# A change to a kernel

A Trainium2 kernel in Tile. Each change is traced through the code before it is run; then its result is given, and at the end why.

## The inputs

From the reference program:

~~~python
D_MODEL = 1024
BATCH = 1
SEQ = 1024
DEPTH = 2
GRID_W = 64
CTX_LEN = 256
A_WIDTH = D_MODEL // 4
A_GROUPS = 4
A_GDIM = A_WIDTH // A_GROUPS
CHUNK = 128
B_HEAD_DIM = 64
B_HEADS = (D_MODEL // 2) // B_HEAD_DIM
B_KV_HEADS = B_HEADS // 4
B_WIDTH = B_HEADS * B_HEAD_DIM
WINDOW = 128
BLOCK = 128
C_V_DIM = 64
C_QK_DIM = C_V_DIM // 2
C_HEADS = (D_MODEL // 4) // C_V_DIM
C_WIDTH = C_HEADS * C_V_DIM
Q_BLOCK = 128
MIX_WIDTH = A_WIDTH + B_WIDTH + C_WIDTH
PROJ_SIZES = (2 * A_WIDTH, B_WIDTH, B_KV_HEADS * B_HEAD_DIM, B_KV_HEADS * B_HEAD_DIM,
              C_HEADS * 2 * C_QK_DIM, C_HEADS * 2 * C_QK_DIM, C_WIDTH)
PROJ_WIDTH = sum(PROJ_SIZES)
D_FF = 256 * ((8 * D_MODEL // 3 + 255) // 256)
CONV_W = 3
ROPE_BASE = 10000.0
EPS = 1e-6
kernel_name = 'hybrid_parallel_heads_diffusion_trunk'
_drawn_inputs = setup_inputs
def setup_inputs(seed: int = 0) -> dict:
    key = jax.random.key(seed)
    ks = jax.random.split(key, 24)
    nrm = jax.random.normal
    f32 = jnp.float32
    L = DEPTH
    D = D_MODEL
    return {
        'x': nrm(ks[0], (BATCH, SEQ, D), f32),
        'c': nrm(ks[1], (BATCH, D), f32),
        'ctx': nrm(ks[2], (BATCH, CTX_LEN, D), f32),
        'c_ctx': nrm(ks[3], (D,), f32),
        'w_ada': nrm(ks[4], (L, D, 6 * D), f32) * (0.25 * D ** -0.5),
        'b_ada': nrm(ks[5], (L, 6 * D), f32) * 0.01,
        'norm1_g': 1.0 + 0.02 * nrm(ks[6], (L, D), f32),
        'norm2_g': 1.0 + 0.02 * nrm(ks[7], (L, D), f32),
        'w_in': nrm(ks[8], (L, D, PROJ_WIDTH), f32) * D ** -0.5,
        'a_ws': nrm(ks[9], (L, A_GROUPS, CHUNK, CHUNK), f32) * CHUNK ** -0.5,
        'a_bs': 1.0 + 0.02 * nrm(ks[10], (L, A_GROUPS, CHUNK), f32),
        'b_qnorm': 1.0 + 0.02 * nrm(ks[11], (L, B_HEAD_DIM), f32),
        'b_knorm': 1.0 + 0.02 * nrm(ks[12], (L, B_HEAD_DIM), f32),
        'b_sink': 0.5 * nrm(ks[13], (L, B_HEADS), f32),
        'c_qnorm': 1.0 + 0.02 * nrm(ks[14], (L, C_QK_DIM), f32),
        'c_knorm': 1.0 + 0.02 * nrm(ks[15], (L, C_QK_DIM), f32),
        'c_lam': 0.1 * nrm(ks[16], (L, 4, C_QK_DIM), f32),
        'c_subln': 1.0 + 0.02 * nrm(ks[17], (L, C_V_DIM), f32),
        'w_out': nrm(ks[18], (L, MIX_WIDTH, D), f32) * MIX_WIDTH ** -0.5,
        'w_up': nrm(ks[19], (L, D, 2 * D_FF), f32) * D ** -0.5,
        'conv_w': nrm(ks[20], (L, CONV_W, 1, 2 * D_FF), f32) * CONV_W ** -0.5,
        'conv_b': 0.01 * nrm(ks[21], (L, 2 * D_FF), f32),
        'w_down': nrm(ks[22], (L, D_FF, D), f32) * D_FF ** -0.5,
    }
def setup_inputs(seed=0):
    import zlib
    import numpy as np
    out = dict(_drawn_inputs(seed))
    spreads = {}
    factors = {'ctx': 3.442,
     'c_ctx': 2.785,
     'b_ada': 4.085,
     'norm1_g': 8.0,
     'norm2_g': 8.0,
     'a_bs': 8.0,
     'b_qnorm': 8.0,
     'b_knorm': 8.0,
     'b_sink': 8.0,
     'c_qnorm': 8.0,
     'c_knorm': 8.0,
     'c_lam': 8.0,
     'c_subln': 64.0,
     'conv_b': 8.0}
    for name, (base, spread) in spreads.items():
        noise = np.random.default_rng([zlib.crc32(name.encode()), seed]).standard_normal(out[name].shape)
        drawn = base * np.exp(spread * noise) if base else spread * noise
        out[name] = __import__('jax').numpy.asarray(drawn.astype(out[name].dtype))
    for name, factor in factors.items():
        out[name] = (out[name] * factor).astype(out[name].dtype)
    return out
~~~

## The kernel

This version passes the check below. Parts that the changes do not touch are left out, as marked.

~~~python
import math
from contextlib import ExitStack
import numpy as np
import concourse.bass as bass
import concourse.tile as tile
from concourse import mybir
from concourse._compat import with_exitstack
F32 = mybir.dt.float32
F32R = mybir.dt.float32r
BF16 = mybir.dt.bfloat16
AF = mybir.ActivationFunctionType
ALU = mybir.AluOpType
AX = mybir.AxisListType
PSUM = bass.MemoryType.PSUM
DRAM = bass.MemoryType.DRAM
HK = (16, 13, 20, 12)
WD = ("dddd", "dddd", "dddd", "dddd")
NE = ("d", "d", "d", "d", "d")
AD = "mmmmd"
AN = "am"
NF = (4, 4, 4, 4, 3, 3)
NH = (14, 20)
P = 128
D = 1024
KT = D // P
SEQ = 1024
LC = 256
NT = SEQ + LC
NLT = SEQ // P
DEPTH = 2
DFF = 2816
NFF = DFF // P
EPS = 1e-6
NEG = -1.0e30
CK, BK, CQ, BQ = 0, 256, 384, 640
NQK = 1152
KEYS = {"ck": (CK, 256, 32), "bk": (BK, 128, 64), "cq": (CQ, 256, 32), "bq": (BQ, 512, 64)}
TERMS = ((0, 0), (0, 1), (1, 0))
@with_exitstack
def trunk(ctx: ExitStack, tc: tile.TileContext, a: dict):
    nc = tc.nc
    act, dve, pool, pe, sp = nc.scalar, nc.vector, nc.gpsimd, nc.tensor, nc.sync
    def mkpool(name, bufs, side="left", space=None):
        kw = {"space": space} if space is not None else {}
        return tc.alloc_tile_pool(name=name, bufs=bufs, side=side, reuse_waits="tile", **kw)
    const = ctx.enter_context(tc.tile_pool(name="const", bufs=1))
    dram = ctx.enter_context(tc.tile_pool(name="dram", bufs=1, space=DRAM))
    wr = ctx.enter_context(tc.tile_pool(name="wr", bufs=3))
    ws = ctx.enter_context(tc.tile_pool(name="ws", bufs=3))
    sm = ctx.enter_context(tc.tile_pool(name="sm", bufs=4))
    cst = const.tile([P, 2 * P + 8], F32, name="cst")
# ... lines 52 to 55 left out
    cbf = const.tile([P, 3 * P], BF16, name="cbf")
    ident_bf, mask_l, mask_u = cbf[:, 0:P], cbf[:, P:2 * P], cbf[:, 2 * P:3 * P]
    NR = 42
    cols = const.tile([P, NR], F32, name="cols")
    bcol = const.tile([P, DEPTH, 48], F32, name="bcol")
    mods = const.tile([P, DEPTH, 48, 2], F32, name="mods")
    amod = const.tile([P, DEPTH, 2, KT, 2], F32, name="amod")
    cw = const.tile([P, DEPTH, 4, 2 * NFF], F32, name="cw")
    bsh = const.tile([P, DEPTH, 4], F32, name="bsh")
    sg = const.tile([P, DEPTH], F32, name="sg")
    nsink = const.tile([P, DEPTH, 8], F32, name="nsink")
    nlam = const.tile([P, DEPTH], F32, name="nlam")
    cpad = const.tile([P, KT, 32], F32, name="cpad")
    four = const.tile([P, 32], F32, name="four")
    st = {"wd": 0}
    wb = {"zs": 4, "sq": 3, "kn": 3, "st": 2}
    xh = const.tile([P, KT], F32, name="xh")
    hal = const.tile([P, 2, KT, 2], F32R, name="hal")
    x_s = dram.tile([P, KT, NT], F32, name="x_s")
    qk_s = {(L, cb): dram.tile([2, n, NT], F32, name=f"qk_s{cb}{L}") for L in range(DEPTH)
            for cb, n in ((3, 256), (2, 384), (1, 512))}
    vb_s = [dram.tile([P, NT // P, P], F32, name=f"vb_s{L}") for L in range(DEPTH)]
    vc_s = [dram.tile([P, 4, NT // P, 64], F32, name=f"vc_s{L}") for L in range(DEPTH)]
    o_s = [dram.tile([2, D, NT], F32, name=f"o_s{L}") for L in range(DEPTH)]
    tab_s = {(L, k): dram.tile([NT, 2, KEYS[k][2]], F32, name=f"tab_{k}{L}") for L in range(DEPTH) for k in KEYS}
    E_ = {'p': pool, 'd': dve}
    def bcast_row(ap1, n):
        return ap1.rearrange("(o n) -> o n", o=1).to_broadcast([P, n])
    def sub(eng, lo, src, hi):
        eng.tensor_tensor(out=lo, in0=src, in1=hi.bitcast(F32), op=ALU.subtract)
    def wunit(src, nk, ncol, ws=ws, eng=dve):
        raw = wr.tile([P, nk, ncol], F32, tag="raw", name="raw")
        sp.dma_start(out=raw, in_=src.rearrange("(k p) c -> p k c", p=P))
        hl = ws.tile([P, 2, nk, ncol], F32R, tag="ws", name="wsp")
        act.activation(out=hl[:, 0], in_=raw, func=AF.Copy)
        if eng is pool and nk * ncol > 256:
            for k in range(nk):
                sub(eng, hl[:, 1, k], raw[:, k], hl[:, 0, k])
        else:
            sub(eng, hl[:, 1], raw, hl[:, 0])
        return hl
    def mm3(ps, w, h, nk, stat_w=True, first=True, last=True):
        for k in range(nk):
            for q, (i, j) in enumerate(TERMS):
                s = first and k == 0 and q == 0
                e = last and k == nk - 1 and q == 2
                if stat_w:
                    pe.matmul(ps, w(i, k), h(j, k), start=s, stop=e)
                else:
                    pe.matmul(ps, h(i, k), w(j, k), start=s, stop=e)
    def mod_chunk(L, ch, mkps, mkpt, ev, mkraw):
        ps = mkps()
        for q in range(4):
            raw = mkraw()
            sp.dma_start(out=raw, in_=a["w_ada"][L, q * 256:q * 256 + 256, ch * 512:ch * 512 + 512]
                         .rearrange("(k p) c -> p k c", p=P))
            for i in range(2):
# ... lines 113 to 116 left out
        for c in range(4):
            pe.transpose(pt[:, c * P:c * P + P], ev[:, c * P:c * P + P], ident)
        md = mods[:, L, ch * 4:ch * 4 + 4, :]
        dve.tensor_reduce(out=md, in_=pt.rearrange("p (c j s) -> p c s j", j=4, s=32)[:, :, 0:2, :], axis=AX.X,
                          op=ALU.add)
        dve.tensor_tensor(out=md, in0=md, in1=bcol[:, L, ch * 4:ch * 4 + 4].unsqueeze(2).to_broadcast([P, 4, 2]),
                          op=ALU.add)
    def mod_wide(L, ch, ns, mkraw, mkacc, mktr):
        acc = [mkacc() for _ in range(ns)]
        for j in range(4):
            raw = mkraw()
            sp.dma_start(out=raw, in_=a["w_ada"][L, j * 256:j * 256 + 256, ch * 512:ch * 512 + 512]
                         .rearrange("(k p) c -> p k c", p=P))
            for k in range(2):
                for s in range(ns):
                    c1 = cpad[:, 2 * j + k, s:s + 1]
                    if j == 0 and k == 0:
                        act.activation(out=acc[s], in_=raw[:, k], func=AF.Identity, scale=c1)
                    else:
                        pr = mktr()
                        act.activation(out=pr, in_=raw[:, k], func=AF.Identity, scale=c1)
                        pool.tensor_tensor(out=acc[s], in0=acc[s], in1=pr, op=ALU.add)
        for s in range(ns):
            tr = mktr()
            dve.transpose(tr, acc[s])
            dve.tensor_reduce(out=st["modr"][:, :, ch, :, s].rearrange("p b m -> p m b"),
                              in_=tr.rearrange("p (m b j) -> p m b j", b=4, j=32), axis=AX.X, op=ALU.add)
    def mod_sum(L, c0, c1, ns, mkps):
        ps = mkps()
        n = (c1 - c0) * 4 * ns
        for b in range(4):
            pe.matmul(ps[32 * b:32 * b + 32, 0:n], four, st["modr"][:, b, c0:c1, :, 0:ns].rearrange("p c m s -> p (c m) s"),
                      start=True, stop=True)
        dve.tensor_tensor(out=mods[:, L, 4 * c0:4 * c1, 0:ns], in0=ps[:, 0:n].rearrange("p (c s) -> p c s", s=ns),
                          in1=bcol[:, L, 4 * c0:4 * c1].unsqueeze(2).to_broadcast([P, 4 * (c1 - c0), ns]), op=ALU.add)
    def mod_scale(L, which):
        g = cols[:, 16 * L + 8 * which:16 * L + 8 * which + 8]
        c0 = 8 + 24 * which
        for s in range(2 - L * which):
            dve.scalar_tensor_tensor(out=amod[:, L, which, :, s], in0=mods[:, L, c0:c0 + 8, s], scalar=1.0,
                                     in1=g, op0=ALU.add, op1=ALU.mult)
    def norm_front(src, mkps, mkbig, f=None, ss=None):
        ms = sm.tile([P, 2], F32, tag="nms", name="nms")
        if ss is None:
            sq = mkbig()
            act.activation(out=sq, in_=src, func=AF.Square)
            red = sm.tile([P, P], F32, tag="red", name="red", bufs=1)
            for w_ in (4, 2):
                dve.tensor_tensor(out=sq[:, 0:w_], in0=sq[:, 0:w_], in1=sq[:, w_:2 * w_], op=ALU.add)
            dve.tensor_tensor(out=red, in0=sq[:, 0], in1=sq[:, 1], op=ALU.add)
            ps = mkps()
            pe.transpose(ps[:, 0:P], red, ident)
            ss = ms[:, 0:1]
            dve.tensor_reduce(out=ss, in_=ps[:, 0:P], axis=AX.X, op=ALU.add)
        dve.tensor_scalar(out=ms[:, 1:2], in0=ss, scalar1=1.0 / D, scalar2=EPS, op0=ALU.mult, op1=ALU.add)
        rs = sm.tile([P, 1], F32, tag="nrs", name="nrs")
        pool.tensor_tensor(out=rs, in0=ms[:, 1:2], in1=mhalf[:, 0:1], op=ALU.pow)
        dg = sm.tile([P, P], F32, tag="dg", name="dg", bufs=2)
        dve.tensor_scalar(out=dg, in0=ident, scalar1=rs, scalar2=None, op0=ALU.mult)
        bc = mkps()
        pe.matmul(bc[:, 0:P], ones, dg, start=True, stop=True)
        f = mkbig() if f is None else f
        dve.tensor_tensor(out=f, in0=src, in1=bc[:, 0:P].unsqueeze(1).to_broadcast([P, KT, P]), op=ALU.mult)
        return f
    def norm_back(L, which, f, s, hi, lo, eng=pool, add='a'):
        for k in range(KT):
            sc, sh = amod[:, L, which, k, s:s + 1], mods[:, L, 24 * which + k, s:s + 1]
            if add == 'd' or (add == 'm' and k % 2):
                dve.tensor_scalar(out=f[:, k], in0=f[:, k], scalar1=sc, scalar2=sh, op0=ALU.mult, op1=ALU.add)
            else:
                act.activation(out=f[:, k], in_=f[:, k], func=AF.Identity, scale=sc, bias=sh)
        act.activation(out=hi, in_=f, func=AF.Copy)
        sub(eng, lo, f, hi)
    def norm_tile(L, which, src, s, hi, lo, mkps, mkbig, f=None, ss=None, eng=pool, add='a'):
        norm_back(L, which, norm_front(src, mkps, mkbig, f, ss), s, hi, lo, eng, add)
    def setup_c(ini, ips):
        cc = ini.tile([16, P], F32, name="cc")
        sp.dma_start(out=cc[0:8], in_=a["c"][0].rearrange("(k p) -> k p", p=P))
        sp.dma_start(out=cc[8:16], in_=a["c_ctx"].rearrange("(k p) -> k p", p=P))
        pr = ips()
        pe.transpose(pr[:, :16], cc, ident[:16, :16])
        th = ini.tile([P, 2, 16], F32, name="th")
        dve.tensor_copy(th[:, 0], pr[:, :16])
        act.activation(out=th[:, 1], in_=th[:, 0], func=AF.Tanh, scale=0.5)
        dve.scalar_tensor_tensor(out=th[:, 1], in0=th[:, 1], scalar=1.0, in1=th[:, 0], op0=ALU.add, op1=ALU.mult)
        dve.memset(cpad, 0.0)
        dve.tensor_reduce(out=four, in_=ident.rearrange("p (a i) -> p i a", i=32), axis=AX.X, op=ALU.add)
        for s in range(2):
            dve.tensor_scalar(out=cpad[:, :, s], in0=th[:, 1, 8 * s:8 * s + 8], scalar1=0.5, scalar2=None,
                              op0=ALU.mult)
        brow = ini.tile([96, P], F32, name="brow")
        sp.dma_start(out=brow, in_=a["b_ada"].rearrange("l (m p) -> (l m) p", p=P))
        pb = ips()
        pe.transpose(pb[:, :96], brow, ident[:96, :96])
        dve.tensor_copy(bcol, pb[:, :96].rearrange("p (l m) -> p l m", l=2))
    def setup(ini, ips):
        rows = ini.tile([NR, P], F32, name="rows")
        for L in range(DEPTH):
            sp.dma_start(out=rows[16 * L:16 * L + 8], in_=a["norm1_g"][L].rearrange("(k p) -> k p", p=P))
            sp.dma_start(out=rows[16 * L + 8:16 * L + 16], in_=a["norm2_g"][L].rearrange("(k p) -> k p", p=P))
            sp.dma_start(out=rows[32 + 4 * L:36 + 4 * L], in_=a["a_bs"][L])
            for h in range(2):
                sp.dma_start(out=rows[40 + L:41 + L, 64 * h:64 * h + 64], in_=a["c_subln"][L:L + 1, :])
        pr = ips()
        pe.transpose(pr[:, :NR], rows, ident[:NR, :NR])
        dve.tensor_copy(cols, pr[:, :NR])
    def load_wst(L, p, tag, mkp):
        wsr = p.tile([P, 512], F32, tag=tag, name="wsr", bufs=wb["zs"])
        sp.dma_start(out=wsr.rearrange("p (g q) -> p g q", g=4), in_=a["a_ws"][L].rearrange("g p q -> p g q"))
        pw = mkp()
        for g in range(4):
            pe.transpose(pw[:, g * P:g * P + P], wsr[:, g * P:g * P + P], ident)
        wst = st["wst"] = p.tile([P, 4, P], F32, tag="wst", name="wst", bufs=1)
        dve.tensor_copy(wst, pw.rearrange("p (g q) -> p g q", g=4))
    def setup2(ini, L, mkp):
        if L == 0:
            mk = ini.tile([P, 3 * P], F32, name="mk")
            sp.dma_start(out=mk, in_=a["k_mask"])
            dve.tensor_copy(cbf, mk)
            dve.tensor_scalar(out=bsh, in0=cols[:, 32:40].rearrange("p (l g) -> p l g", l=2), scalar1=0.5,
                              scalar2=None, op0=ALU.mult)
        for nm, d in (("c", 32), ("b", 64)):
            base = ini.tile([P, 2, NT // P, d], F32, tag=f"base{nm}", name="tbase")
            sp.dma_start(out=base, in_=a[f"k_rope_{nm}"].rearrange("(i p) c d -> p c i d", p=P))
            for w in "kq":
                gt = ini.tile([P, 2, d], F32, tag="gt", name="gt", bufs=2)
                sp.dma_start(out=gt[:, 0], in_=bcast_row(a[f"{nm}_{w}norm"][L], d))
                if w == "q":
                    dve.tensor_scalar(out=gt[:, 0], in0=gt[:, 0], scalar1=float(d) ** -0.5, scalar2=None,
                                      op0=ALU.mult)
                gg = gt.rearrange("p c (a b f) -> p c a b f", a=2, b=2)
                for b in range(2):
                    dve.tensor_copy(gg[:, 1, :, b, :], gg[:, 0, :, 1 - b, :])
                tb = ini.tile([P, 2, NT // P, d], F32, tag="tb", name="tb")
                for c in range(2):
                    E_["dp"[L]].tensor_tensor(out=tb[:, c], in0=base[:, c],
                                       in1=gt[:, c].unsqueeze(1).to_broadcast([P, NT // P, d]), op=ALU.mult)
                for c in range(2):
                    sp.dma_start(out=tab_s[L, nm + w][:, c].rearrange("(i p) d -> p i d", p=P), in_=tb[:, c])
        li = 0.8 - 0.6 * math.exp(-0.3 * L)
        dve.tensor_scalar(out=sg[:, L:L + 1], in0=cols[:, 40 + L:41 + L], scalar1=1.0 - li, scalar2=None,
                          op0=ALU.mult)
        snk = ini.tile([P, 8], F32, tag="snk", name="snk")
        sp.dma_start(out=snk, in_=bcast_row(a["b_sink"][L], 8))
        dve.tensor_scalar(out=nsink[:, L, :], in0=snk, scalar1=-1.0, scalar2=None, op0=ALU.mult)
        lp = ini.tile([P, 4, 32], F32, tag="lp", name="lp")
        sp.dma_start(out=lp, in_=bcast_row(a["c_lam"][L].rearrange("m d -> (m d)"), 128)
                     .rearrange("p (m d) -> p m d", m=4))
        pd = ini.tile([P, 2, 32], F32, tag="pd", name="pd")
        dve.tensor_tensor(out=pd, in0=lp[:, 0:4:2, :], in1=lp[:, 1:4:2, :], op=ALU.mult)
        sd = ini.tile([P, 2], F32, tag="sd", name="sd")
        dve.tensor_reduce(out=sd, in_=pd, axis=AX.X, op=ALU.add)
        act.activation(out=sd, in_=sd, func=AF.Exp)
        dve.scalar_tensor_tensor(out=nlam[:, L:L + 1], in0=sd[:, 1:2], scalar=-li, in1=sd[:, 0:1],
                                 op0=ALU.add, op1=ALU.subtract)
    def setup3(ini, L, mkp):
        cr = ini.tile([2 * NFF, 4, P], F32, tag="cr", name="cr")
        for j in range(3):
            sp.dma_start(out=cr[:, j, :], in_=a["conv_w"][L, j, 0].rearrange("(f p) -> f p", p=P))
        sp.dma_start(out=cr[:, 3, :], in_=a["conv_b"][L].rearrange("(f p) -> f p", p=P))
        pc = mkp()
        for j in range(4):
            pe.transpose(pc[:, j * 44:j * 44 + 44], cr[:, j, :], ident[:44, :44])
        dve.tensor_copy(cw[:, L], pc[:, :176].rearrange("p (j f) -> p j f", j=4))
        dve.tensor_scalar(out=cw[:, L, :, NFF:], in0=cw[:, L, :, NFF:], scalar1=0.5, scalar2=None, op0=ALU.mult)
    def load_x(i, wk, mkps):
        src = a["x"][0, i * P:i * P + P, :] if i < NLT else a["ctx"][0, (i - NLT) * P:(i - NLT) * P + P, :]
        xin = wk.tile([P, D], F32, tag="xin", name="xin")
        sp.dma_start(out=xin, in_=src)
        xc = wk.tile([P, KT, P], F32, tag="xc", name="xc", bufs=3)
        sq = wk.tile([P, D], F32, tag="nb", name="nb")
        ss = sm.tile([P, 1], F32, tag="xss", name="xss")
        act.activation(out=sq, in_=xin, func=AF.Square, accum_out=ss)
        for g in range(2):
            px = mkps()
            for k in range(4):
                kk = 4 * g + k
                pe.transpose(px[:, k * P:k * P + P], xin[:, kk * P:kk * P + P], ident)
            if g:
                dve.tensor_copy(xc[:, 4:8], px.rearrange("p (k t) -> p k t", k=4))
            else:
                act.activation(out=xc[:, 0:4], in_=px.rearrange("p (k t) -> p k t", k=4), func=AF.Copy)
        sp.dma_start(out=x_s[:, :, i * P:i * P + P], in_=xc)
        return xc, ss
    def reload_x(i, wk):
        xc = wk.tile([P, KT, P], F32, tag="xc", name="xc", bufs=1)
        sp.dma_start(out=xc, in_=x_s[:, :, i * P:i * P + P])
        return xc
    def rms_rope(L, zap, key, ti, wk, kn):
        _, n, d = KEYS[key]
        ns = n // d
        tb = wk.tile([P, 2, 64], F32, tag="tab", name="tab", bufs=2)
        sp.dma_start(out=tb[:, :, :d], in_=tab_s[L, key][ti * P:ti * P + P])
        sq = wk.tile([P, 512], F32, tag="sq", name="sq", bufs=wb["sq"])
        act.activation(out=sq[:, :n], in_=zap, func=AF.Square)
        ss = sm.tile([P, 2, 8], F32, tag="ss", name="ss")
# ... lines 313 to 315 left out
        rs = sm.tile([P, 8], F32, tag="rs", name="rs")
# ... lines 317 to 319 left out
        r2 = wk.tile([P, 512], F32, tag="sq", name="r2", bufs=wb["sq"])
# ... lines 321 to 330 left out
    def to_scratch(src, nct, wk, mkps, store):
        tp = mkps()
        for c in range(nct):
            pe.transpose(tp[:, c * P:c * P + P], src[:, c * P:c * P + P], ident)
        st = wk.tile([P, 2 * 512], F32R, tag="st", name="st", bufs=wb["st"])
        n = nct * P
        act.activation(out=st[:, 0:n], in_=tp[:, :n], func=AF.Copy)
        sub(dve, st[:, n:2 * n], tp[:, :n], st[:, 0:n])
        store(st[:, 0:2 * n].bitcast(F32).rearrange("p (h c t) -> p h c t", h=2, t=P))
    def to_qk(src, nct, L, cb, ti, wk, mkps):
        dst = qk_s[L, cb][:, 0:nct * P, ti * P:ti * P + P]
        def store(st):
            if nct * P == qk_s[L, cb].shape[1]:
                sp.dma_start(out=dst.rearrange("h (c p) t -> p (h c) t", p=P), in_=st.rearrange("p h c t -> p (h c) t"))
            else:
                sp.dma_start(out=dst.rearrange("h p t -> p h t"), in_=st[:, :, 0])
        to_scratch(src, nct, wk, mkps, store)
    def inproj_w(L, cb, wx):
        return [wunit(a["w_in"][L, u * 256:u * 256 + 256, cb * 512:cb * 512 + 512], 2, 512, wx if u == 3 else ws,
                      eng=E_[WD[st["wd"]][u]]) for u in range(4)]
    def inproj(L, cb, tiles, hts, wk, wx, mkz, mkps, ws_=None):
        last = L == DEPTH - 1
        ws_ = ws_ or inproj_w(L, cb, wx)
        for i in tiles:
            kvonly = last and i >= NLT
            if kvonly and cb < 2:
                continue
            n = 256 if (kvonly and cb == 2) else 512
            zs = wk.tile([P, 512], F32, tag="zs", name="zs", bufs=wb["zs"])
            z = mkz()
            mm3(z[:, :n], lambda j, k: ws_[k // 2][:, j, k % 2, 0:n], lambda j, k: hts[i][:, j, k, :], KT, stat_w=False)
            act.activation(out=zs[:, :n], in_=z[:, :n], func=AF.Copy)
            z = zs
            if cb == 3:
                sp.dma_start(out=vc_s[L][:, :, i, :], in_=z[:, 256:512].rearrange("p (n d) -> p n d", d=64))
                ko = wk.tile([P, 512], F32, tag="kn", name="ko", bufs=wb["kn"])
                rms_rope(L, z[:, 0:256], "ck", i, wk, ko[:, 0:256])
                to_qk(ko, 2, L, 3, i, wk, mkps)
            elif cb == 2:
                sp.dma_start(out=vb_s[L][:, i, :], in_=z[:, 128:256])
                ko = wk.tile([P, 512], F32, tag="kn", name="ko", bufs=wb["kn"])
# ... lines 372 to 377 left out
            elif cb == 1:
                ko = wk.tile([P, 512], F32, tag="kn", name="kn", bufs=wb["kn"])
                rms_rope(L, z, "bq", i, wk, ko)
                to_qk(ko, 4, L, 1, i, wk, mkps)
            else:
                x2 = wk.tile([P, 512], F32, tag="sq", name="x2", bufs=wb["sq"])
# ... lines 384 to 389 left out
                sv_ = wk.tile([P, 512], F32, tag="kn", name="sv_", bufs=wb["kn"])
                act.activation(out=sv_[:, :256], in_=g[:, 256:512], func=AF.Square)
                ss = sm.tile([P, 2, 8], F32, tag="ss", name="ss")
# ... lines 393 to 396 left out
                rs = sm.tile([P, 8], F32, tag="rs", name="rs")
# ... lines 398 to 410 left out
                def store(st):
                    for h in range(2):
                        sp.dma_start(out=o_s[L][h, 0:256, i * P:i * P + P].rearrange("(c p) t -> p c t", p=P),
                                     in_=st[:, h])
                to_scratch(g, 2, wk, mkps, store)
        return ws_
    EW, KB = 642, 3
    def negmax(neg, s_ap, init, acc):
        dve.tensor_scalar(out=neg, in0=s_ap, scalar1=-1.0, scalar2=init, op0=ALU.mult, op1=ALU.min, accum_out=acc)
    def attend(units):
        units[0][0]()
        for i, (_, scores) in enumerate(units):
            if i + 1 < len(units):
                units[i + 1][0]()
            scores()
    def units_b(L, tiles, at, mkS, mkT, mkO):
# ... lines 427 to 436 left out
        def unit(g):
            u = {}
            def load():
                if g == 0:
                    V = both["V"] = at.tile([P, 6, P], F32, tag="V", name="Vb", bufs=1)
# ... lines 442 to 444 left out
                K = u["K"] = [at.tile([P, NT], F32R, tag="K", name="Kb", bufs=KB) for _ in range(2)]
# ... lines 446 to 451 left out
                qp = at.tile([P, 4, 2 * P], F32R, tag="q", name="qb", bufs=1)
# ... lines 453 to 458 left out
            def scores():
                K, q = u["K"], u["q"]
                u["dg"] = dgs = [at.tile([P, 4, P], F32, tag="dgb", name="dgb", bufs=2) for _ in tiles]
                lss = [sm.tile([P, 4], F32, tag="ls", name="ls") for _ in tiles]
                for hp in range(2):
                    pp = []
                    for ti, n in enumerate(tiles):
# ... lines 466 to 469 left out
                        pb = at.tile([P, 2, EW], F32, tag="e", name="pb", bufs=4)
# ... lines 471 to 473 left out
                        for j in range(2):
                            hd = 4 * g + 2 * hp + j
                            dve.tensor_copy(pb[:, j, nk:nk + 1], nsink[:, L, hd:hd + 1])
                            nms.append(sm.tile([P, 2], F32, tag="nm", name="nm"))
                        for j in range(2 if nw else 0):
                            hd = 4 * g + 2 * hp + j
                            lhs = q[ti][:, 2 * hp + j, :]
                            S = mkS()
# ... lines 482 to 489 left out
                        S = mkS()
# ... lines 491 to 509 left out
            def outputs(hp, pp):
                V = both["V"]
# ... lines 512 to 515 left out
                for kk in range(max(len(x_[1]) for x_ in info) + 1):
                    tis = [ti for ti in range(nq) if kk < len(info[ti][1])]
                    new = None
                    if tis:
# ... lines 520 to 524 left out
                        PT = at.tile([P, 512], F32, tag="PT", name="PT", bufs=3)
# ... lines 526 to 544 left out
                ob = at.tile([P, 512], F32, tag="PT", name="ob", bufs=3)
                act.activation(out=ob[:np_], in_=po[:np_], func=AF.Copy)
                dve.tensor_tensor(out=ob[:np_], in0=bc[:np_], in1=ob[:np_], op=ALU.mult)
                st = [at.tile([P, 512], F32R, tag="PT", name="stb", bufs=3) for _ in range(2)]
# ... lines 549 to 557 left out
    def units_c(L, hd, groups, at, mkS, mkT, mkO):
# ... lines 559 to 563 left out
        def unit(gi, tiles):
            nq = len(tiles)
            u = {}
            def load():
                if gi == 0:
                    K = head["K"] = [at.tile([P, NT], F32R, tag="K", name="Kc", bufs=KB) for _ in range(2)]
# ... lines 570 to 574 left out
                    V = head["V"] = at.tile([P, NT // P, 64], F32, tag="V", name="Vc", bufs=1)
                    sp.dma_start(out=V[:, :nkt], in_=vc_s[L][:, hd, k0 // P:])
                q = u["q"] = at.tile([P, 2, 2 * P], F32R, tag="qc", name="qc", bufs=2)
# ... lines 578 to 584 left out
            def scores():
                K, q = head["K"], u["q"]
                l1 = u["l1"] = sm.tile([P, 2, 2], F32, tag="l1", name="l1")
                Ps = []
                for ti in range(nq):
                    es = []
                    for m in range(2):
                        nm = sm.tile([P, 3], F32, tag="nmc", name="nmc")
                        e = at.tile([P, 2 * EW], F32, tag="e", name="ec", bufs=4)
                        acc = 3.0e38
                        for c, o in enumerate(range(0, nk, 512)):
                            w_ = min(512, nk - o)
                            S = mkS()
# ... lines 598 to 603 left out
                    rho = sm.tile([P, 2], F32, tag="rho", name="rho")
# ... lines 605 to 611 left out
            def outputs(Ps):
                V = head["V"]
# ... lines 614 to 616 left out
                def pv():
                    q0 = ready.pop(0)
                    nb = min(4, nkt - q0)
                    for b in range(nb):
                        for ti in range(nq):
                            pe.matmul(po[64 * ti:64 * ti + 64, 0:P], V[:, q0 + b, :],
                                      PTs[q0, ti][:, b * P:b * P + P],
                                      start=(q0 + b == 0), stop=(q0 + b == nkt - 1))
                    return nb * 233.0
                for q0, ti in todo:
# ... lines 627 to 630 left out
                    PT = PTs[q0, ti] = at.tile([P, 512], F32, tag="PT", name="PT", bufs=3)
# ... lines 632 to 639 left out
                on = at.tile([P, P], F32, tag="on", name="on")
                act.activation(out=on[:nr], in_=po[:nr, 0:P], func=AF.Copy)
                tail(on)
            def tail(on):
# ... lines 644 to 647 left out
                oq = at.tile([P, P], F32, tag="on", name="oq")
                act.activation(out=oq[:, :nr], in_=tq[:, :nr], func=AF.Copy)
                tq = oq
                o2 = at.tile([P, P], F32, tag="on", name="o2")
                act.activation(out=o2[:, :nr], in_=tq[:, :nr], func=AF.Square)
                ss = sm.tile([P, 2], F32, tag="css", name="css")
                dve.tensor_reduce(out=ss[:, :nq], in_=o2[:, :nr].rearrange("p (s d) -> p s d", d=64), axis=AX.X,
                                  op=ALU.add)
                rl = sm.tile([P, 2], F32, tag="rl", name="rl")
# ... lines 657 to 661 left out
                rs = sm.tile([P, 2], F32, tag="crs", name="crs")
                pool.tensor_tensor(out=rs[:, :nq], in0=ss[:, :nq], in1=mhalf[:, :nq], op=ALU.pow)
                dve.tensor_tensor(out=rs[:, :nq], in0=rs[:, :nq], in1=rl[:, :nq], op=ALU.mult)
                o3 = at.tile([P, P], F32, tag="on", name="o3")
# ... lines 666 to 670 left out
                st = at.tile([P, 2, P], F32R, tag="stc", name="stc", bufs=1)
# ... lines 672 to 679 left out
        return [unit(gi, t) for gi, t in enumerate(groups)]
    def attn_b(L, tiles, at, mkS, mkT, mkO):
        attend(units_b(L, tiles, at, mkS, mkT, mkO))
    def attn_c(L, hd, groups, at, mkS, mkT, mkO):
        attend(units_c(L, hd, groups, at, mkS, mkT, mkO))
    def prep_loads(L, G, p):
        wd = G["W"]
        xg = p.tile([P, KT, wd], F32, tag="xg", name="xg", bufs=1)
        oT = p.tile([P, 2, KT, wd], F32R, tag="h", name="oT", bufs=1)
        def load(k):
            for (xc, n, pieces) in G["op"]:
                for (tok, o, m, s) in pieces:
                    for h in range(2):
                        sp.dma_start(out=oT[:, h, k:k + 2, xc + o:xc + o + m].bitcast(F32),
                                     in_=o_s[L][h, k * P:k * P + 2 * P, tok:tok + m].rearrange("(c p) t -> p c t", p=P))
        return xg, oT, [lambda k=k: load(k) for k in range(0, KT, 2)]
    def prep(L, G, p, mp, pl=None, lo=dve):
        wd = G["W"]
        xg, oT, loads = pl or prep_loads(L, G, p)
        while loads:
            loads.pop(0)()
        if G["xh"]:
            dve.tensor_copy(xg[:, :, 0], xh)
        for (xc, n, pieces) in G["op"]:
            for ct in range(KT):
                w = wunit(a["w_out"][L][:, ct * P:ct * P + P], KT, P, eng=lo)
                ps = mkz()
                mm3(ps[:, :n], lambda j, k: w[:, j, k, :], lambda j, k: oT[:, j, k, xc:xc + n], KT)
                for (tok, o, m, s) in pieces:
                    xs = xg[:, ct, xc + o:xc + o + m]
                    sp.dma_start(out=xs, in_=x_s[:, ct, tok:tok + m])
                    dve.scalar_tensor_tensor(out=xs, in0=ps[:, o:o + m], scalar=mods[:, L, 16 + ct, s:s + 1], in1=xs,
                                             op0=ALU.mult, op1=ALU.add)
        hT = p.tile([P, 2, KT, wd], F32R, tag="h", name="h2", bufs=1)
        if G["xh"]:
            dve.tensor_copy(hT[:, :, :, 0:2], hal.bitcast(F32))
        big = lambda: mp.tile([P, KT, P], F32, name="nb", tag="nb", bufs=2)
        for i, (xc, hc, s) in enumerate(G["norm"]):
            norm_tile(L, 1, xg[:, :, xc:xc + P], s, hT[:, 0, :, hc:hc + P], hT[:, 1, :, hc:hc + P], mkU, big,
                      add=AN[L])
        def halo():
            if G["halo"] is not None:
                hc, xc = G["halo"]
                dve.tensor_copy(hal, hT[:, :, :, hc:hc + 2].bitcast(F32))
                dve.tensor_copy(xh, xg[:, :, xc])
        return xg, hT, halo
    GB = 5
    def mlp(L, G, xg, hT, halo, mp, hook=lambda f: None, lo=dve):
# ... lines 728 to 733 left out
        WM = N + (N & 1)
        def up(f):
            t2 = []
            for half in range(2):
# ... lines 738 to 741 left out
                t = mp.tile([P, N + (N & 1)], F32, tag=f"t{half}", name="t")
# ... lines 743 to 757 left out
            th = mp.tile([P, N + (N & 1)], F32, tag="th", name="th", bufs=1)
# ... lines 759 to 761 left out
            g = mp.tile([P, 2, WM], F32R, tag="g", name="g", bufs=GB)
# ... lines 763 to 790 left out
    def finish(L, G, xg, mp):
        if L < DEPTH - 1:
            for ct in range(KT):
                for (tok, xc, n) in G["out"]:
                    sp.dma_start(out=x_s[:, ct, tok:tok + n], in_=xg[:, ct, xc:xc + n])
            return
        for (tok, xc, n) in G["out"]:
            for o in range(0, n, P):
                m = min(P, n - o)
                ot = mp.tile([P, KT, P], F32, name="ot", tag="nb", bufs=2)
                for g in range(2):
                    px = mkT()
                    for k in range(4):
                        pe.transpose(px[:m, k * P:k * P + P], xg[:, 4 * g + k, xc + o:xc + o + m], ident)
                    if g:
                        dve.tensor_copy(ot[:m, 4:8], px[:m].rearrange("p (k t) -> p k t", k=4))
                    else:
                        act.activation(out=ot[:m, 0:4], in_=px[:m].rearrange("p (k t) -> p k t", k=4), func=AF.Copy)
                m16 = m - m % 16
                for r0, r1 in ((0, m16), (m16, m)):
                    if r1 > r0:
                        sp.dma_start(out=a["out"][0, tok + o + r0:tok + o + r1, :],
                                     in_=ot[r0:r1].rearrange("p k t -> p (k t)"))
# ... lines 814 to 823 left out
    G1 = [dict(id="a", xh=False, W=256, op=[(0, 256, [(0, 0, 256, 0)])], norm=[(0, 0, 0), (128, 128, 0)],
               halo=(254, 255), segs=[(0, 256, [(0, 256, 0, 255, 0, 0)])], out=[(0, 0, 255)]),
          dict(id="b", xh=True, W=386, op=[(1, 384, [(256, 0, 384, 0)])], norm=nrm(3), halo=(384, 384),
               segs=[(0, 386, [(0, 386, 1, 385, 0, 0)])], out=[(255, 0, 384)]),
          dict(id="c", xh=True, W=386, op=[(1, 384, [(640, 0, 384, 0)])], norm=nrm(3), halo=None,
               segs=[(0, 386, [(0, 386, 1, 386, 0, 0)])], out=[(639, 0, 385)])]
# ... lines 830 to 834 left out
    mkS = lambda: psS.tile([P, 512], F32, tag="S", name="S")
    mkT = lambda: psT.tile([P, 512], F32, tag="T", name="T", bufs=2)
    mkU = lambda: psT.tile([P, 512], F32, tag="U", name="U")
    mkO = lambda: psA.tile([P, 512], F32, tag="O", name="O")
    zc = [0, False]
    def mkz():
        zc[0] += 1
        if zc[1] and zc[0] % 2:
            return psS.tile([P, 512], F32, tag="S", name="zS")
        return psD.tile([P, 512], F32, tag="z", name="z")
    def wide(on):
        zc[1] = on
    def norms(L, tiles, hts, hp, nwk, mk, at=None, pre=None, eng='p', add='a'):
        if at is not None:
            big = lambda: at.tile([P, 2 * EW], F32, tag="e", name="nb", bufs=4)[:, :D].rearrange(
                "p (k t) -> p k t", t=P)
        else:
            big = lambda: nwk.tile([P, KT, P], F32, tag="nb", name="nb", bufs=2 - L)
        def load(i):
            if L == 0:
                return load_x(i, nwk, mk)
            if at is None:
                return reload_x(i, nwk), None
            xc = big()
            sp.dma_start(out=xc, in_=x_s[:, :, i * P:i * P + P])
            return xc, None
        ahead = 1 - L
        q = pre or [load(i) for i in tiles[:ahead]]
        ahead = 2 if pre else ahead
        for n, i in enumerate(tiles):
            q += [load(j) for j in tiles[len(q):n + ahead + 1]]
            xc, ss = q[n]
            h = hp.tile([P, 2, KT, P], F32R, tag="h", name="h")
            if ss != "done":
                norm_front(xc, mk, big, xc, ss)
            norm_back(L, 0, xc, int(i >= NLT), h[:, 0], h[:, 1], E_[eng[n % len(eng)]], add[n % len(add)])
            hts[i] = h
    nwk = mkpool("nwk0", 2, "left")
    ini2 = mkpool("ini2", 1, "left")
    wx = mkpool("wx0", 1, "right")
    ini = mkpool("ini", 1, "right")
    setup_c(ini, mkU)
    def modwide(L, ch, ns, p):
        mod_wide(L, ch, ns, lambda: p.tile([P, 2, 512], F32, tag="mraw", name="mraw", bufs=3),
                 lambda: p.tile([P, 512], F32, tag="mev", name="mev", bufs=2),
                 lambda: p.tile([P, 512], F32, tag="mtr", name="mtr", bufs=2))
    def modset(L, chs, evp, evt, rawp, rawt, rawb, mkps, mkpt):
        for ch in chs:
            mod_chunk(L, ch, mkps, mkpt, evp.tile([P, 512], F32, tag=evt, name="mev", bufs=wb.get(evt, 1)),
                      lambda: rawp.tile([P, 2, 512], F32, tag=rawt, name="mraw", bufs=rawb))
    modset(0, (2,), ini, "mev", ini, "mraw", 16, mkz, mkU)
    setup(ini, mkU)
    def load_norm(i):
        xc, ss = load_x(i, nwk, mkT)
        norm_front(xc, mkT, None, xc, ss)
        return xc, "done"
    pre = [load_norm(i) for i in (8, 9)]
    modset(0, (3, 0, 1), ini, "mev", ini, "mraw", 16, mkz, mkU)
    mod_scale(0, 0)
    w3 = inproj_w(0, 3, wx)
    pre.append(load_norm(0))
    ini.release()
    hp = mkpool("h0", 8, "right")
    wk = mkpool("wk0", 2, "right")
    hts = {}
    def ipset(L, tiles, cbs, wk_=None, wx_=None, w=None):
        for cb in cbs:
            wl = inproj(L, cb, tiles, hts, wk_ or wk, wx_ or wx, mkz, mkU, w)
            w = None
        return wl
    al, be = (8, 9, 0, 1, 2), (3, 4, 5, 6, 7)
    norms(0, al, hts, hp, nwk, mkT, pre=pre, eng=NE[0], add=AD[0])
    setup2(ini2, 0, mkU)
    ipset(0, al, (3, 2), w=w3)
    setup3(ini2, 0, mkU)
    norms(0, be, hts, hp, nwk, mkT, eng=NE[1], add=AD[1])
    ini2.release()
    nwk.release()
    load_wst(0, wk, "zs", mkU)
    at = mkpool("at0", 2, "left")
    ipset(0, al, (1,))
    for hd in range(4):
        attn_c(0, hd, [(8, 9)], at, mkS, mkT, mkO)
    for t in ((8, 9), (0, 1)):
        attn_b(0, t, at, mkS, mkT, mkO)
    ipset(0, al, (0,))
    st["wd"] = 1
    ipset(0, be, (3, 2))
    for hd in range(4):
        attn_c(0, hd, [(0, 1)], at, mkS, mkT, mkO)
    ipset(0, be, (1,))
    modset(0, range(4, 8), wk, "kn", wr, "raw", 3, mkz, mkU)
    ipset(0, be, (0,))
    modset(0, range(8, 12), wk, "kn", wr, "raw", 3, mkz, mkU)
    mod_scale(0, 1)
    wk.release()
    hp.release()
    wx.release()
    def attn(L, tiles):
        for t in tiles:
            attn_b(L, t, at, mkS, mkT, mkO)
        for hd in range(4):
            attn_c(L, hd, tiles, at, mkS, mkT, mkO)
    def ahead(L, G, p, f, at_f, key):
        if f == at_f - 4:
            st["pl"] = prep_loads(L, G, p)
        if at_f - 4 <= f < at_f:
            st["pl"][2].pop(0)()
        if f == at_f:
            st[key] = prep(L, G, p, M, st["pl"])
    M = mkpool("M0", 2, "right")
    X2 = mkpool("X2", 1, "right")
    X1 = mkpool("X1", 1, "right")
    attn(0, [(2, 3)])
    x1 = prep(0, G0[0], X1, M)
    attn(0, [(4, 5), (6, 7)])
    def hook(f):
        ahead(0, G0[1], X2, f, HK[0], "x2")
    mlp(0, G0[0], *x1, M, hook, pool)
    finish(0, G0[0], x1[0], M)
    X1.release()
    at.release()
    X3 = mkpool("X3", 1, "left")
    ini = mkpool("mo0", 1, "right")
    modr = lambda: st.update(modr=ini.tile([P, 4, 12, 4, 2], F32, name="modr"))
    modr()
    def hook(f):
        ahead(0, G0[2], X3, f, HK[1], "x3")
        if f in (0, 3, 6, 9):
            modwide(1, f // 3, 2, ini)
    wide(True)
    mlp(0, G0[1], *st["x2"], M, hook)
    finish(0, G0[1], st["x2"][0], M)
    mod_sum(1, 0, 4, 2, mkU)
    ini.release()
    X2.release()
    M.release()
    M = mkpool("M1", 2, "left")
    hp = mkpool("h1", 4, "right")
    nwk = mkpool("nwk1", 2, "right")
    ini = mkpool("mo1", 1, "right")
    modr()
    hts = {}
    al, be = (8, 9, 0, 1), (2, 3, 4, 5, 6, 7)
    def hook(f):
        if f < 8:
            modwide(1, 4 + f, 1, ini)
        if f == 3:
            setup2(ini, 1, mkT)
            setup3(ini, 1, mkT)
        if f == NH[0]:
            mod_sum(1, 4, 12, 1, mkU)
            mod_scale(1, 0)
            mod_scale(1, 1)
            ini.release()
            st["wd"] = 2
            wb.update({k: 2 for k in wb})
            st["wk"] = mkpool("wk1", 2, "right")
            st["wx"] = mkpool("wx1", 1, "right")
            norms(1, al, hts, hp, nwk, mkT, eng=NE[2], add=AD[2])
        if f == NH[1]:
            ipset(1, al, (2,), st["wk"], st["wx"])
    mlp(0, G0[2], *st["x3"], M, hook)
    finish(0, G0[2], st["x3"][0], M)
    M.release()
    X3.release()
    wk, wx = st["wk"], st["wx"]
# ... lines 1002 to 1005 left out
    norms(1, be[:4], hts, hp2, nwk, mkT, at, eng=NE[3], add=AD[3])
    w = ipset(1, al, (3,))
    norms(1, be[4:], hts, hp, nwk, mkT, at, eng=NE[4], add=AD[4])
    ipset(1, be, (3, 2), w=w)
    wide(False)
    for hd in range(4):
        attn_c(1, hd, [(0, 1)], at, mkS, mkT, mkO)
    ipset(1, al[2:] + be, (1,))
    attn_b(1, (0, 1), at, mkS, mkT, mkO)
    ipset(1, al[2:] + be, (0,))
    hp2.release()
    wx.release()
    wk.release()
    nwk.release()
    hp.release()
    M = mkpool("M2", 2, "right")
    X2 = mkpool("X5", 1, "right")
    X1 = mkpool("X4", 1, "right")
    for t in A1[0]:
        attn_b(1, t, at, mkS, mkT, mkO)
    for hd in range(4):
        attn_c(1, hd, A1[0], at, mkS, mkT, mkO)
    x1 = prep(1, G1[0], X1, M)
# ... lines 1029 to 1032 left out
    def hook(f):
        ahead(1, G1[1], X2, f, HK[2], "x2")
    mlp(1, G1[0], *x1, M, hook, pool)
    finish(1, G1[0], x1[0], M)
    X1.release()
    at.release()
    X3 = mkpool("X6", 1, "left")
    def hook(f):
        ahead(1, G1[2], X3, f, HK[3], "x3")
    mlp(1, G1[1], *st["x2"], M, hook, pool)
    finish(1, G1[1], st["x2"][0], M)
    wide(True)
    mlp(1, G1[2], *st["x3"], M)
# ... lines 1046 to 1053 left out
_INS = ['x', 'c', 'ctx', 'c_ctx', 'w_ada', 'b_ada', 'norm1_g', 'norm2_g', 'w_in', 'a_ws', 'a_bs', 'b_qnorm',
        'b_knorm', 'b_sink', 'c_qnorm', 'c_knorm', 'c_lam', 'c_subln', 'w_out', 'w_up', 'conv_w', 'conv_b', 'w_down']
def _rope_table(d):
    rows = SEQ // 64
    row = np.repeat(np.arange(rows, dtype=np.float32), 64)
    col = np.tile(np.arange(64, dtype=np.float32), rows)
    nf = d // 4
    inv = np.float32(10000.0) ** (-np.arange(nf, dtype=np.float32) / np.float32(nf))
    ang = np.stack([row[:, None] * inv, col[:, None] * inv], axis=1).astype(np.float32)
    cos, sin = np.cos(ang), np.sin(ang)
    c = np.concatenate([np.stack([cos, cos], axis=2).reshape(SEQ, d), np.ones((LC, d))])
    s = np.concatenate([np.stack([-sin, sin], axis=2).reshape(SEQ, d), np.zeros((LC, d))])
    return np.ascontiguousarray(np.stack([c, s], axis=1).astype(np.float32))
def _constants():
    k = np.ones((P, 2 * P + 8), np.float32)
    i = np.arange(P)
    k[:, 0:P] = np.eye(P)
    k[:, 2 * P:] = -0.5
    m = np.zeros((P, 3 * P), np.float32)
    m[:, 0:P] = np.eye(P)
    m[:, P:2 * P] = np.where(i[None, :] >= i[:, None], 0.0, NEG)
    m[:, 2 * P:3 * P] = np.where(i[None, :] <= i[:, None], 0.0, NEG)
    return {"k_const": k, "k_mask": m, "k_rope_b": _rope_table(64), "k_rope_c": _rope_table(32)}
def kernel(**inputs):
# ... lines 1078 to 1083 left out
    for n, v in src.items():
        arrays[f"in_{n}_dram"] = v
        aps[n] = nc.dram_tensor(f"in_{n}_dram", v.shape, mybir.dt.from_np(v.dtype), kind="ExternalInput").ap()
    aps["out"] = nc.dram_tensor("out_0_dram", (1, SEQ, D), F32, kind="ExternalOutput").ap()
# ... lines 1088 to 1092 left out
~~~

## The check

Each version is built for the chip and then run in the instruction-level simulator with its race detector on. The run must end, and the outputs must be finite and agree with the reference within bounds. A version can fail by a data race, a semaphore race, a deadlock, NaN or inf, wrong values, a read of memory that it has not written, or a refusal by the build. The simulator fills memory that was never written with NaN and refuses most reads of bytes that still belong to an earlier tile. Tile gives a tile its slot at its first write; tiles of one tag take their slots in the order in which the code first writes them, while other ready work may be reordered; a deadlock over slots is found when the kernel is built. The race detector takes semaphore waits and drains, with what follows from them, as order. Queue order serves between TensorE's matmuls and transposes, except in the row-tile case below; on another engine it does not order a compute instruction's write after an earlier compute instruction's read, whatever the distance. It also counts as data races, when nothing orders them, two engines on one PSUM bank and 32-partition quadrant, reads included; two matmuls from different row tiles of one tiling mode into one bank and quadrant; and two Pool instructions in which different Q7 cores both read or both write the same 16 partitions, the cores being counted from each operand's start partition. A wait on an engine's compute instruction covers its earlier compute instructions. Most reads of SBUF or PSUM bytes last written under another tensor's name are refused, padding included.

## Change 1, to the kernel above

~~~diff
--- before.py
+++ after.py
@@ -279,10 +279,13 @@
             pe.transpose(pc[:, j * 44:j * 44 + 44], cr[:, j, :], ident[:44, :44])
         dve.tensor_copy(cw[:, L], pc[:, :176].rearrange("p (j f) -> p j f", j=4))
         dve.tensor_scalar(out=cw[:, L, :, NFF:], in0=cw[:, L, :, NFF:], scalar1=0.5, scalar2=None, op0=ALU.mult)
-    def load_x(i, wk, mkps):
+    def fetch_x(i, wk):
         src = a["x"][0, i * P:i * P + P, :] if i < NLT else a["ctx"][0, (i - NLT) * P:(i - NLT) * P + P, :]
         xin = wk.tile([P, D], F32, tag="xin", name="xin")
         sp.dma_start(out=xin, in_=src)
+        return xin
+    def load_x(i, wk, mkps, xin=None):
+        xin = fetch_x(i, wk) if xin is None else xin
         xc = wk.tile([P, KT, P], F32, tag="xc", name="xc", bufs=3)
         sq = wk.tile([P, D], F32, tag="nb", name="nb")
         ss = sm.tile([P, 1], F32, tag="xss", name="xss")
@@ -348,10 +351,12 @@
     def inproj_w(L, cb, wx):
         return [wunit(a["w_in"][L, u * 256:u * 256 + 256, cb * 512:cb * 512 + 512], 2, 512, wx if u == 3 else ws,
                       eng=E_[WD[st["wd"]][u]]) for u in range(4)]
-    def inproj(L, cb, tiles, hts, wk, wx, mkz, mkps, ws_=None):
+    def inproj(L, cb, tiles, hts, wk, wx, mkz, mkps, ws_=None, between=None):
         last = L == DEPTH - 1
         ws_ = ws_ or inproj_w(L, cb, wx)
         for i in tiles:
+            if between:
+                between(i)
             kvonly = last and i >= NLT
             if kvonly and cb < 2:
                 continue
@@ -884,28 +889,34 @@
                       lambda: rawp.tile([P, 2, 512], F32, tag=rawt, name="mraw", bufs=rawb))
     modset(0, (2,), ini, "mev", ini, "mraw", 16, mkz, mkU)
     setup(ini, mkU)
-    def load_norm(i):
-        xc, ss = load_x(i, nwk, mkT)
+    def load_norm(i, xin=None):
+        xc, ss = load_x(i, nwk, mkT, xin)
         norm_front(xc, mkT, None, xc, ss)
         return xc, "done"
     pre = [load_norm(i) for i in (8, 9)]
     modset(0, (3, 0, 1), ini, "mev", ini, "mraw", 16, mkz, mkU)
     mod_scale(0, 0)
     w3 = inproj_w(0, 3, wx)
-    pre.append(load_norm(0))
+    xins = [fetch_x(i, nwk) for i in (0, 1)]
     ini.release()
     hp = mkpool("h0", 8, "right")
     wk = mkpool("wk0", 2, "right")
     hts = {}
-    def ipset(L, tiles, cbs, wk_=None, wx_=None, w=None):
+    def ipset(L, tiles, cbs, wk_=None, wx_=None, w=None, between=None):
         for cb in cbs:
-            wl = inproj(L, cb, tiles, hts, wk_ or wk, wx_ or wx, mkz, mkU, w)
+            wl = inproj(L, cb, tiles, hts, wk_ or wk, wx_ or wx, mkz, mkU, w, between)
             w = None
         return wl
     al, be = (8, 9, 0, 1, 2), (3, 4, 5, 6, 7)
-    norms(0, al, hts, hp, nwk, mkT, pre=pre, eng=NE[0], add=AD[0])
+    norms(0, al[:2], hts, hp, nwk, mkT, pre=pre, eng=NE[0], add=AD[0])
+    def between(i):
+        n = al.index(i) + 2
+        if n < len(al):
+            j = al[n]
+            norms(0, (j,), hts, hp, nwk, mkT, pre=[load_norm(j, xins.pop(0) if xins else None)], eng=NE[0], add=AD[0])
+    ipset(0, al, (3,), w=w3, between=between)
     setup2(ini2, 0, mkU)
-    ipset(0, al, (3, 2), w=w3)
+    ipset(0, al, (2,))
     setup3(ini2, 0, mkU)
     norms(0, be, hts, hp, nwk, mkT, eng=NE[1], add=AD[1])
     ini2.release()
@@ -945,9 +956,8 @@
     M = mkpool("M0", 2, "right")
     X2 = mkpool("X2", 1, "right")
     X1 = mkpool("X1", 1, "right")
-    attn(0, [(2, 3)])
     x1 = prep(0, G0[0], X1, M)
-    attn(0, [(4, 5), (6, 7)])
+    attn(0, [(2, 3), (4, 5), (6, 7)])
     def hook(f):
         ahead(0, G0[1], X2, f, HK[0], "x2")
     mlp(0, G0[0], *x1, M, hook, pool)
@@ -1021,11 +1031,11 @@
     M = mkpool("M2", 2, "right")
     X2 = mkpool("X5", 1, "right")
     X1 = mkpool("X4", 1, "right")
+    x1 = prep(1, G1[0], X1, M)
     for t in A1[0]:
         attn_b(1, t, at, mkS, mkT, mkO)
     for hd in range(4):
         attn_c(1, hd, A1[0], at, mkS, mkT, mkO)
-    x1 = prep(1, G1[0], X1, M)
     for t in A1[1]:
         attn_b(1, t, at, mkS, mkT, mkO)
     for hd in range(4):
~~~

### Trace

**Step 1. The hunks in order.**
- H1: `load_x` is split. `fetch_x(i, wk)` allocates tag `xin` and starts its DMA; `load_x` takes an optional `xin`.
- H2: `inproj` gains `between`, called at the top of each tile trip.
- H3: `load_norm(i, xin=None)` passes `xin` on.
- H4: `pre.append(load_norm(0))` goes. `xins` holds the fetched rows of tiles 0 and 1, from `nwk`.
- H5: `ipset` passes `between` through.
- H6: `norms` runs on `al[:2]` only; `between` norms tiles 0, 1, 2 later. `ipset(0, al, (3,), w=w3, between=between)` now stands ahead of `setup2(ini2, 0, mkU)`, and `ipset(0, al, (2,))` after it.
- H7: `prep(0, G0[0], X1, M)` moves ahead of `attn` on (2, 3).
- H8: `prep(1, G1[0], X1, M)` moves ahead of the `A1[0]` attention.

**Step 2. H1, H3, H4: slots of `xin`.** `nwk` has bufs=2, so `xin` has two slots. First writes run in the order 8, 9, 0, 1, 2, then `be`. Does fetching 0 and 1 early need a slot that never frees? Tile 0 takes the slot of tile 8, whose readers are the `act.activation(out=sq, in_=xin, ...)` and eight transposes of `load_norm(8)`, all issued earlier in the code. Tile 1 takes that of tile 9 in the same way. Tile 2 is fetched inside `between(0)`, after `load_x` of tile 0 has been traced in `between(8)`. No cycle. The shape `[P, D]` and the DMA operands are the same as before.

**Step 3. H6: the trips of `between`.** With `al = (8, 9, 0, 1, 2)`:
- i=8: n=2, j=0, `xins.pop(0)` gives the rows of tile 0.
- i=9: n=3, j=1, which gives the rows of tile 1.
- i=0: n=4, j=2, `xins` is empty, so `None` and a fresh fetch.
- i=1 and i=2: n=5 and 6, nothing.

Inside `norms(0, (j,), ..., pre=[...])`, `q` has one entry, and `tiles[1:3]` of a one-element tuple is empty. `xc, ss = q[0]` has `ss == "done"`, so only `norm_back` follows, and then `hts[j] = h`. Tile 0 is ready in `hts` two trips before `hts[0]` is read, and the same holds for 1 and 2. No KeyError and no wrong tile.

The first call, `norms(0, al[:2], ..., pre=pre)`, has two `pre` entries and also loads nothing more. `int(i >= NLT)` gives 1 for 8 and 9, and 0 for the others, as it should. `NE[0]` is `"d"` and `AD[0]` is `"m"`, each indexed at 0. Before, `eng[n % 1]` and `add[n % 1]` gave the same letters for every tile.

**Step 4. H6: slots of `xc` and `h`.** `xc` has bufs=3. Tiles 8, 9 and 0 fill three slots; tile 1 needs that of 8, which `norm_back(8)` has finished with in earlier code. `h` has 8 slots and five are used. `hp` is made after `ini.release()` and ahead of the first `norms`, as before. PSUM tag `T` is used by the transposes and by `bc`, each with its readers traced next to it; `z` and `U` belong to other tags. This closes.

**Step 5. H6: who writes what the `cb == 3` projection reads?** In `inproj` with cb=3 each tile runs `rms_rope(L, z[:, 0:256], "ck", i, wk, ko[:, 0:256])`. Its printed lines begin:

`tb = wk.tile([P, 2, 64], F32, tag="tab", ...)`
`sp.dma_start(out=tb[:, :, :d], in_=tab_s[L, key][ti * P:ti * P + P])`

For the first trip L=0, key="ck", ti=8, d=32: rows 1024 to 1151 of `tab_s[0, "ck"]`, a DRAM tile `[1280, 2, 32]`.

Which lines write `tab_s[0, "ck"]`? The only printed writer is in `setup2`: `sp.dma_start(out=tab_s[L, nm + w][:, c]..., in_=tb[:, c])`, with nm="c", w="k". `setup2(ini2, 0, mkU)` is called once for L=0. In the version before, that call stood between `norms(0, al, ...)` and `ipset(0, al, (3, 2), w=w3)`, so it came first. After the change the order is `norms(al[:2])`, `ipset(0, al, (3,), ...)`, `setup2`.

Could an earlier call have filled it? `setup_c` writes `cpad`, `four` and `bcol`; `setup` writes `cols`; `modset` and `load_norm` do not touch it. The printed code between the pools and the projection shows no other writer.

Could scheduling save it? Tile draws dependencies from the traced order. A read traced ahead of the write makes the write wait for the read, so the table DMA is held behind the load. Reordering of ready work cannot turn this into a read after write.

The same happens on all five trips: i=9 reads rows 1152 to 1279, i=0 rows 0 to 127, i=1 rows 128 to 255, i=2 rows 256 to 383. All of these precede the writer. The left-out lines of `rms_rope` come after this load and cannot undo it. This is a read of DRAM bytes that nothing has written, on every schedule.

**Step 6. The other products of `setup2` and `setup3`.** `cbf`, `bsh`, `sg`, `nsink` and `nlam` serve attention or cb=0, which still come later. `ipset(0, al, (2,))` reads table "bk" after `setup2`, which is sound. Only the "ck" read is exposed.

**Step 7. H8: `prep(1, G1[0])` moved up.** G1[0] has `op=[(0, 256, [(0, 0, 256, 0)])]`, tokens 0 to 255. Those columns of `o_s[1]` come from `ipset(..., (0,))` over `al[2:] + be`, which includes 0 and 1, from `attn_b(1, (0, 1), ...)` and from the `attn_c(1, hd, [(0, 1)], ...)` loop, all before the move target. `x_s` for those tokens was written by `finish(0, ...)`. The columns are complete without `A1[0]`.

**Step 8. H7: `prep(0, G0[0])` moved up.** The definition of `G0` is left out. Heads of tiles (8, 9) and (0, 1) are done before this point; whether G0[0] takes any token of (2, 3) is not shown, so this remains open. It would be met later than step 5 in any case.

**Step 9. Weighing.** The slot changes and the `between` indices hold, and layer 1's moved `prep` has its inputs. The certain fault is the rotary table: the cb=3 projection of layer 0 loads `tab_s[0, "ck"]` before `setup2` stores it. The class is a read of never-written memory. NaN in the normalised keys would be its consequence, met after the load itself. A race is not the form, since the later write is ordered behind the read. A refusal by the builder because the tile has no slot at the read is possible but is supported by no printed line. The forecast is an unwritten read, met at the first `tb` load for tile 8.

Verdict before the run: it reads memory that it has not written, or goes out of bounds (chance of passing: 3 in 100).

### Result

The version produced NaN or inf.

~~~text
NonfiniteError: tab_ck0_98 has 8192 nan elements, 100%
~~~

## Why change 1 failed

Another version passed the same check. Against the failing version (the hunks that bear on the fault; 5 others are left out):

~~~diff
--- before.py
+++ after.py
@@ -914,8 +917,8 @@
         if n < len(al):
             j = al[n]
             norms(0, (j,), hts, hp, nwk, mkT, pre=[load_norm(j, xins.pop(0) if xins else None)], eng=NE[0], add=AD[0])
+    setup2(ini2, 0, mkU)
     ipset(0, al, (3,), w=w3, between=between)
-    setup2(ini2, 0, mkU)
     ipset(0, al, (2,))
     setup3(ini2, 0, mkU)
     norms(0, be, hts, hp, nwk, mkT, eng=NE[1], add=AD[1])
~~~

The first projection block now reads a rotary table that nothing has filled. `ipset(0, al, (3,), w=w3, between=between)` stands before `setup2(ini2, 0, mkU)`. Its `rms_rope(L, z[:, 0:256], "ck", i, wk, ko[:, 0:256])` loads `tab_s[L, key][ti * P:ti * P + P]`. The only printed writer of `tab_s[0, "ck"]` is the DMA from `tb` inside `setup2`.

The simulator fills unwritten memory with NaN. One load takes 128 rows of 2 x 32 values, 128 x 64 = 8192 elements, which is the "8192 nan elements, 100%" of the message. The name `tab_ck0_98` fits `name=f"tab_{k}{L}"`. That it is the load of the first tile, 8, is likely, as the message gives no rows.

The rule is Tile's: it draws dependencies in traced order, so a read traced before the write is not held for it, and the later write waits for the read.

The repair moves `setup2(ini2, 0, mkU)` above the cb=3 `ipset`, so that write comes first and the loads wait for it. This is a cure. A chip would be harmed too: no NaN fill is there, but the keys of all five tiles of `al` would be rotated with whatever the DRAM scratch held (not run).

The trace in hindsight. The cause was right, but the reported class was missed: the result is NaN, found in the table read itself. Step 5 decided it, with the reader, the single printed writer and their order.

Step 9 is false in "NaN in the normalised keys would be its consequence, met after the load itself": the message finds the NaN in `tab_ck0`, 8192 of 8192 elements, not in the keys. Its remark that a builder refusal was possible is answered: the build went through.

Step 8 rested on the left-out `G0` and stayed open. Five hunks between the failing and the passing version are left out, so it is not shown whether the passing version keeps the moved `prep(0, G0[0], X1, M)` and `prep(1, G1[0], X1, M)`.

To carry over. When a call that fills a DRAM scratch table is moved or a consumer is split off ahead of it, find the writer of every table the consumer loads and confirm that it is traced earlier. In this checker an unwritten F32 DRAM tile shows up as NaN at its first read.
